# A change to a kernel

A Trainium2 kernel in raw Bass. Each change is traced through the code before it is run; then its result is given, and at the end why.

## The inputs

From the reference program:

~~~python
D_MODEL = 1024
BATCH = 1
SEQ = 2048
DEPTH = 1
N_META = 16
RWKV_WIDTH = D_MODEL // 2
HEAD_DIM = 64
RWKV_HEADS = RWKV_WIDTH // HEAD_DIM
W_LORA = 64
A_LORA = 64
G_LORA = 128
RWKV_PROJ = 3 * RWKV_WIDTH + W_LORA + A_LORA + G_LORA
RWKV_SPLITS = [RWKV_WIDTH, 2 * RWKV_WIDTH, 3 * RWKV_WIDTH, 3 * RWKV_WIDTH + W_LORA, 3 * RWKV_WIDTH + W_LORA + A_LORA]
GN_EPS = 64e-5
S5_WIDTH = D_MODEL // 2
S5_GROUP = 16
S5_GROUPS = S5_WIDTH // S5_GROUP
S5_STATE = 64
N_BRANCH = 2
PROJ_WIDTH = RWKV_PROJ + S5_WIDTH + N_BRANCH * D_MODEL
D_FF = 2816
CONV_W = 3
RMS_EPS = 1e-6
kernel_name = "rwkv7_s5_gated_hybrid_block"
~~~

The reference program's inputs, by name, type and shape:

~~~text
x: float32 [1, 2048, 1024]
meta_tokens: float32 [16, 1024]
norm_mix_pre: float32 [1, 1024]
norm_mix_post: float32 [1, 1024]
w_in: float32 [1, 1024, 4352]
rwkv_shift_mu: float32 [1, 1792]
rwkv_w0: float32 [1, 512]
rwkv_w_up: float32 [1, 64, 512]
rwkv_a0: float32 [1, 512]
rwkv_a_up: float32 [1, 64, 512]
rwkv_g_up: float32 [1, 128, 512]
rwkv_k_k: float32 [1, 512]
rwkv_k_a: float32 [1, 512]
rwkv_r_k: float32 [1, 8, 64]
rwkv_ln_gain: float32 [1, 512]
rwkv_ln_bias: float32 [1, 512]
rwkv_w_branch: float32 [1, 512, 1024]
s5_lambda_re: float32 [1, 32, 64]
s5_lambda_im: float32 [1, 32, 64]
s5_log_dt: float32 [1, 32]
s5_b_re: float32 [1, 32, 64, 16]
s5_b_im: float32 [1, 32, 64, 16]
s5_c_re: float32 [1, 32, 16, 64]
s5_c_im: float32 [1, 32, 16, 64]
s5_d: float32 [1, 512]
s5_w_glu: float32 [1, 512, 2048]
w_out: float32 [1, 1024, 1024]
norm_ffn_pre: float32 [1, 1024]
norm_ffn_post: float32 [1, 1024]
ffn_w_up: float32 [1, 1024, 5632]
ffn_conv_w: float32 [1, 3, 2816]
ffn_conv_b: float32 [1, 2816]
ffn_w_down: float32 [1, 2816, 1024]
~~~

## The kernel

This version passes the check below. Parts that the changes do not touch are left out, as marked.

~~~python
import math
from contextlib import ExitStack
import concourse.bass as bass
from concourse import mybir
F32 = mybir.dt.float32
F32R = mybir.dt.float32r
BF16 = mybir.dt.bfloat16
ALU = mybir.AluOpType
ACT = mybir.ActivationFunctionType
P = 128
D_MODEL, SEQ, N_META = 1024, 2048, 16
T = N_META + SEQ
KD = D_MODEL // P
SLOTS = 2
RMS_EPS, GN_EPS = 1e-6, 64e-5
RWKV_WIDTH, HEAD_DIM = D_MODEL // 2, 64
PAIRS = RWKV_WIDTH // P
RWKV_PROJ = 3 * RWKV_WIDTH + 256
CHUNK = 64
CHUNKS = -(-T // CHUNK)
ROLE_A, ROLE_B, ROLE_K, ROLE_R, ROLE_V = range(5)
S5_GROUPS, S5_GROUP, S5_STATE = 32, 16, 64
S5_CHUNK = P // S5_GROUP
S5_CHUNKS = T // S5_CHUNK
# ... lines 25 to 27 left out
TAB = tuple((sum(TAB_WIDTHS[:j]), n) for j, n in enumerate(TAB_WIDTHS))
# ... lines 29 to 33 left out
UP_COLS = 512
UP_ROW = 516
K4 = RWKV_WIDTH // P
N_BLOCKS = 6
N_TOK = T // N_BLOCKS
COLUMNS = (("mu", M_RWKV), ("w0", PAIRS), ("a0", PAIRS), ("k_k", PAIRS), ("k_a", PAIRS), ("r_k", PAIRS), ("ln_g", PAIRS),
# ... lines 40 to 45 stand in the diff
    for bits in (8, 10):
        unit = 2.0 ** (math.floor(math.log2(rest)) - bits + 1)
        parts.append(math.floor(rest / unit) * unit)
        rest -= parts[-1]
    return parts + [rest]
# ... lines 51 to 57 left out
def norm_in_projection(nc, name, sems, psum, src, gain_rows, x_hi, x_lo, weight, consts, w_tiles, mu, s5_small, s5_bc, s5_tab, s5_u, s5_y, rwkv_out, gate_out, ident, pre,
                       lora, cols, roles_out, bonus_out, g_out, chunk_decay, last_stored):
    (split_hi, split_lo, products_done, evacuated, difference_ready, mixed_ready, stored, pad_ready, s5_stored) = sems(name, [
        "split_hi", "split_lo", "products_done", "evacuated", "difference_ready", "mixed_ready",
        ("stored", 2), "pad_ready", ("s5_stored", 2)])
    (small_loaded, act_small, small_ready, setup_own, setup_done, toep_zeroed, bc_loaded, b_products, b_ready, out_products, out_built,
     in_products, in_built, cs_products, cs_built, rho_copied, kernel_done, kernel_copied, skip_made, kernel_ready, e_turned, e_ready, tab_stored) = sems(name + "_tab", [
# ... lines 65 to 67 left out
    (tab_loaded, u_loaded, starts_cleared, injected, driven, inject_used, summed, scanned, state_ready, y_done, y_ready, y_stored) = sems(name + "_scan", [
        ("tab_loaded", 2), ("u_loaded", 2), "starts_cleared", "injected", "driven", "inject_used", "summed", "scanned", "state_ready", "y_done", "y_ready",
        ("y_stored", 2)])
    rows_loaded, gain_loaded, squares_done, std_ready, rstd_ready, unit_ready, turned, hi_ready, lo_ready, eps_ready = sems(name + "_norm", [
        ("rows_loaded", 4), "gain_loaded", "squares_done", "std_ready", "rstd_ready", "unit_ready", "turned", "hi_ready", "lo_ready", "eps_ready"])
    consts_loaded, weight_loaded = sems(name + "_first", ["consts_loaded", "weight_loaded"])
    (ups_loaded, decay_low_loaded, gate_low_loaded, rk_loaded, v_loaded, row_stored, g_stored, bonus_stored, roles_stored) = sems(name + "_role_dma", [
# ... lines 75 to 96 left out
    with ExitStack() as ctx:
        sb = lambda n, shape, dt=F32: ctx.enter_context(nc.sbuf_tensor(f"{name}_{n}", shape, dt))
        w_hi = sb("w_hi", [P, SLOTS, KD, P], F32R)
        w_lo = sb("w_lo", [P, SLOTS, KD, P], F32R)
        built = ExitStack()
        sb = lambda n, shape, dt=F32: built.enter_context(nc.sbuf_tensor(f"{name}_{n}", shape, dt))
        mixed = sb("mixed", [P, SLOTS, T])
# ... lines 104 to 117 left out
        sb = lambda n, shape, dt=F32: ctx.enter_context(nc.sbuf_tensor(f"{name}_{n}", shape, dt))
# ... lines 119 to 146 left out
        unit, gains, _ = carve((3, D_MODEL), (D_MODEL,), (D_MODEL // 2,))
# ... lines 148 to 159 left out
        with nc.Block() as block:
            @block.sync
            def _(sp):
# ... lines 163 to 172 left out
        WIDTHS = (416, 416, 416, 408, 408)
        NB = len(WIDTHS)
        STARTS = [sum(WIDTHS[:n]) for n in range(NB)]
# ... lines 176 to 205 left out
        col = lambda key, j: cols[:, COL[key] + j:COL[key] + j + 1]
# ... lines 207 to 232 left out
        def _(sp):
# ... lines 234 to 400 left out
        def _(pe):
# ... lines 402 to 583 left out
        def _(act):
# ... lines 585 to 588 left out
            def split(m, v):
                if isinstance(m, int) and m >= TILES:
                    return
                act.wait_ge(weight_loaded, 16 * m + 16)
                act.wait_ge(products_done, SLOTS * NB + FIRST_PRODUCTS - 1 if isinstance(m, int) and m == SLOTS else (m + 1) * NB)
                nc.scalar.activation(w_hi[:, v], weight[:], ACT.Copy).then_inc(split_hi, 1)
# ... lines 595 to 770 left out
        def _(dve):
# ... lines 772 to 776 left out
            def split(m, v):
                if isinstance(m, int) and m >= TILES:
                    return
                dve.wait_ge(split_hi, m + 1)
                V.tensor_tensor(w_lo[:, v], weight[:], w_hi[:, v].bitcast(F32), ALU.subtract).then_inc(split_lo, 1)
# ... lines 782 to 914 left out
            def tables(k):
                gs = bass.ds(2 * k, TWO)
                mult, sub, add = ALU.mult, ALU.subtract, ALU.add
# ... lines 918 to 1069 left out
            def scan_begins():
# ... lines 1071 to 1074 left out
                V.tensor_scalar(one_less[:], cols[:, COL["k_a"]:COL["k_a"] + PAIRS], -1.0, 1.0, ALU.mult, ALU.add).then_inc(ones_ready, 1)
# ... lines 1076 to 1085 left out
                bonus_of(*odd)
                roles_of(*odd)
            tile_loop(dve, tile, scan_begins, gate_tile, tail)
    def store_last_y(sp, done):
        for a in range(C):
# ... lines 1091 to 1097 stand in the diff
    WIDE = LANES * S
    (masks_loaded, pre_loaded, a_loaded, r_loaded, cleared, main_cleared, late_cleared, eps_set, unit_begun, load_begun, hold_begun) = sems(name, [
        "masks_loaded", "pre_loaded", "a_loaded", "r_loaded", "cleared", "main_cleared", "late_cleared", "eps_set", "unit_begun", "load_begun", "hold_begun"])
    (grams_done, masked, q_init, toks_done, toks_ready, x1_turned, x1_ready, lx_done, q_ready, xq_done, x_ready, xt_turned, xt_ready, held) = sems(name + "_pre", [
# ... lines 1102 to 1110 stand in the diff
        pre = sb("pre", [P, 5, LANES, PAIRS, S])
        ar = sb("ar", [P, 2, PAIRS, WIDE])
        grams = sb("grams", [P, LANES, 3, PAIRS, S])
        grams_held = sb("grams_held", [P, LANES, 3, PAIRS, S])
        toks = sb("toks", [P, LANES, 4, PAIRS, HEAD_DIM])
        toks_held = sb("toks_held", [P, LANES, 3, PAIRS, HEAD_DIM])
        l_t = sb("l_t", [P, LANES, PAIRS, S])
        x = sb("x", [P, LANES, PAIRS, S])
        q = sb("q", [P, LANES, PAIRS, HALF])
        q_last = sb("q_last", [P, LANES + 1, PAIRS, S])
        x_t = sb("x_t", [P, LANES, PAIRS, S])
        x_held = sb("x_held", [P, LANES, PAIRS, S])
# ... lines 1123 to 1130 left out
        flat = sb("flat", [P, 2, PAIRS, WIDE])
        post = sb("post", [P, 2, PAIRS, WIDE])
        block = ctx.enter_context(nc.Block())
        LEVELS, FIRST_LEVELS = 5, 3
        BOTH = (0, 1)
# ... lines 1136 to 1140 left out
        col = lambda key, j: cols[:, COL[key] + j:COL[key] + j + 1]
# ... lines 1142 to 1147 left out
        split = lambda t: t.rearrange("p (b i) c -> p b (i c)", b=2)
        YT_BANKS, WUM_BANKS = 4, 6
        def unit(first, place=0):
# ... lines 1151 to 1177 left out
        def _(sp):
# ... lines 1179 to 1181 left out
            def load_pre(g, *roles):
                t0, n = tokens_of(g)
                for r in roles:
                    src = v_dram if r == ROLE_V else prep[r]
                    for lane in BOTH if n == WIDE else (1,):
                        n_l = min(n, S)
                        at_t = t0 + lane * S if n == WIDE else t0
                        sp.dma_start(pre[:, r, lane, :, S - n_l:S], src[:, :, bass.ds(at_t, n_l)].rearrange("j p t -> p j t")).then_inc(pre_loaded, 16)
            def load_main(g, *roles):
                t0, n = tokens_of(g)
                for r in roles:
                    q_, sem = (0, a_loaded) if r == ROLE_A else (1, r_loaded)
                    sp.dma_start(ar[:, q_, :, WIDE - n:WIDE], prep[r][:, :, bass.ds(t0, n)].rearrange("j p t -> p j t")).then_inc(sem, 16)
            def load_post(g):
                t0, n = tokens_of(g)
                for q_, src in enumerate((gate_dram, bonus_dram)):
                    sp.dma_start(post[:, q_, :, WIDE - n:WIDE], src[:, :, bass.ds(t0, n)].rearrange("j p t -> p j t")).then_inc(post_loaded, 16)
            def at_level(g, sem, l):
                sp.wait_ge(sem[0], LEVELS * (g - 1) + l + 1)
            def loads_of(g):
# ... lines 1202 to 1223 left out
                sp.wait_ge(scaled, g - 1)
                sp.sem_inc(load_begun, 1)
                load_post(g - 1)
# ... lines 1227 to 1231 left out
            store_last_y(sp, last_y_stored)
            sp.wait_ge(toks_done[1], 1)
            sp.wait_ge(last_roles_stored, 16)
            load_pre(1, *ALL_ROLES)
            sp.wait_ge(late_cleared, 1)
            load_post(0)
            sp.wait_ge(toks_done[1], 2)
# ... lines 1239 to 1243 left out
            with nc.Fori(0, GROUPS - 3, engines=(sp.engine,), hint_back_edge=True) as i:
                loads_of(i + 2)
            sp.wait_ge(w_done, 2 * GROUPS - 3)
            load_main(GROUPS - 1, ROLE_A)
            sp.wait_ge(y_state, 2 * GROUPS - 3)
            load_main(GROUPS - 1, ROLE_R)
# ... lines 1250 to 1258 stand in the diff
            half = (slice(0, S), slice(S, WIDE))
            QUADS = (((0, 0, 0), (1, 1, 1)), ((0, 0, 1), (1, 1, 0)), ((0, 1, 0), (1, 0, 1)), ((0, 1, 1), (1, 0, 0)))
            ALL = (0, 1, 2, 3)
            HEADS, SWAPPED = range(2)
            def begin():
# ... lines 1264 to 1268 left out
            def products(first, layout, parts, quads=ALL, place=0, across=False, begins=True, ends=True):
                for quad in quads:
                    for p, (in_layout, weights, moving) in enumerate(parts):
                        for b, i, h in QUADS[quad]:
                            inner = i if layout == HEADS else h
                            bank, at_ = (inner, b) if across or in_layout != layout else (b, inner)
                            at_ = place * WIDE + at_ * S
# ... lines 1276 to 1483 left out
        def _(dve):
# ... lines 1485 to 1512 left out
            def updates(n, lanes, l, last=LEVELS - 1):
                for lane in lanes:
                    at(dve, xq_done[lane], LEVELS, seen(n, lane), l + 1)
                    if l < last:
                        x_even = even(x[:, lane], l)
                        V.tensor_tensor(x_even, x_even, by_block(across(lane_unit(lane))[:, :, :, 0:HALF], l), ALU.add).then_inc(x_ready[lane], 1)
                    else:
                        done(dve, u_done, 1, u_before(n, lane))
                        V.tensor_tensor(split(x_held[:, lane]), split(x_t[:, lane]), lane_unit(lane), ALU.add).then_inc(x_ready[lane], 1)
            def state(c, v):
                at(dve, m_done, 1, c, 1)
                done(dve, y_done, 1, c)
                V.tensor_tensor(pairs_of(m[:, 1 - v]), pairs_of(m[:, v]), across(unit(WUM_BANKS)), ALU.add).then_inc(m_half, 1)
                at(dve, m_half, 1, c, 1)
                V.tensor_tensor(m[:, 1 - v], m[:, 1 - v], chunk_decay[:, :, bass.ds(c, 1)].broadcast_to([P, PAIRS, HEAD_DIM]), ALU.mult).then_inc(m_ready, 1)
            OWN = 5
            wide_stat = lambda n: stat[:, n, :].unsqueeze(2).broadcast_to([P, PAIRS, HEAD_DIM])
            def norm_mean(c):
                at(dve, y_ready, 1, c, 1)
                V.tensor_reduce(stat[:, 0, :], y[:], mybir.AxisListType.X, ALU.add).then_inc(norm_own, 1)
                at(dve, norm_own, OWN, c, 1)
                V.tensor_scalar(stat[:, 0, :], stat[:, 0, :], 1.0 / HEAD_DIM, None, ALU.mult).then_inc(norm_own, 1)
                at(dve, norm_own, OWN, c, 2)
                V.tensor_tensor(y[:], y[:], wide_stat(0), ALU.subtract).then_inc(norm_own, 1)
# ... lines 1537 to 1542 stand in the diff
                at(dve, norm_own, OWN, c, 5)
                at(dve, y_turned, 1, c, 1)
                V.tensor_tensor(y_unit[:], y[:], wide_stat(3), ALU.mult).then_inc(normed, 1)
            def step(g, mains, pres):
                n = g + 1
                has_a = 0 in mains
# ... lines 1549 to 1559 stand in the diff
                masks_of(n, 0)
                first_x(n, 0)
                masks_of(n, 1)
                first_x(n, 1)
                if has_a:
                    state(a, 1)
# ... lines 1566 to 1569 left out
                for l in range(LEVELS):
                    if l > 0:
                        products(n, pres, l)
                    if l == LEVELS - 1 and has_a:
                        norm_divide(a)
                    updates(n, pres, l)
# ... lines 1576 to 1593 left out
        def _(act):
            A = nc.scalar
# ... lines 1596 to 1602 left out
            def toks_out(n, lane):
# ... lines 1604 to 1606 left out
                A.activation(toks[:, lane].rearrange("p r (b i) c -> p b r (i c)", b=2),
                             psum[:, YT_BANKS:YT_BANKS + 2, :].rearrange("p b (r x) -> p b r x", r=4), ACT.Copy).then_inc(toks_ready[lane], 1)
            def x1_out(n, lane):
                at(act, x1_turned[lane], 1, seen(n, lane), 1)
                A.activation(split(x_t[:, lane]), lane_unit(lane), ACT.Copy).then_inc(x1_ready[lane], 1)
            def turned_x(n, lanes, l):
                for lane in lanes:
                    at(act, xt_turned[lane], LEVELS - 1, seen(n, lane), l + 1)
                    A.activation(split(x_t[:, lane]), lane_unit(lane), ACT.Copy).then_inc(xt_ready[lane], 1)
            def w_out(c):
                at(act, w_done, 1, c, 1)
                done(act, u_done, 1, c)
                A.activation(pairs_of(w[:]), across(unit(WUM_BANKS)), ACT.Copy).then_inc(w_ready, 1)
            def u_out(c):
                at(act, u_done, 1, c, 1)
                done(act, y_done, 1, c)
                A.activation(pairs_of(u[:]), across(unit(WUM_BANKS)), ACT.Copy).then_inc(u_ready, 1)
            def y_out_of(c):
                at(act, y_done, 1, c, 1)
                done(act, normed, 1, c)
                A.activation(pairs_of(y[:]), across(unit(YT_BANKS)), ACT.Copy).then_inc(y_ready, 1)
            def squares(c):
                at(act, norm_own, 5, c, 3)
                A.activation(y_sq[:], y[:], ACT.Square).then_inc(sq_ready, 1)
            def deviation(c):
                at(act, norm_own, 5, c, 4)
                A.activation(stat[:, 2, :], stat[:, 1, :], ACT.Sqrt, scale=1.0 / HEAD_DIM, bias=eps[:]).then_inc(std_done, 1)
            def y_flat_out(g, parity, lane):
                at(act, y_turned, 1, chunk_of(g, lane), 2)
                act.wait_ge(lo_ready, g + 1)
                A.activation(flat[:, parity, :, lane * S:(lane + 1) * S].rearrange("p (b i) c -> p b i c", b=2),
                             unit(YT_BANKS).rearrange("p b (i c) -> p b i c", i=2), ACT.Copy).then_inc(y_flat, 1)
            def affine(g, parity):
# ... lines 1640 to 1645 stand in the diff
            def step(g, parity, mains, pres):
                n, o = g + 1, 1 - parity
                has_a = 0 in mains
                a, b = chunk_of(g, 0), chunk_of(g, 1)
# ... lines 1650 to 1655 stand in the diff
                    y_out_of(a)
                    w_out(b)
                    y_flat_out(g - 1, o, 1)
                    u_out(b)
                    squares(a)
# ... lines 1661 to 1673 stand in the diff
                if has_a:
                    u_out(a)
                toks_out(n, 0)
                x1_out(n, 0)
                toks_out(n, 1)
# ... lines 1679 to 1683 left out
                turned_x(n, pres, 0)
                w_out(b)
                u_out(b)
                turned_x(n, pres, 1)
                if has_pb:
                    y_flat_out(g - 1, o, 1)
                if has_a:
                    squares(a)
                turned_x(n, pres, 2)
                if has_pb:
                    affine(g - 1, o)
# ... lines 1695 to 1713 left out
        def _(pool):
            G = nc.gpsimd
            G.memset(pre[:, 3:5, 1].rearrange("p r j t -> p r (j t)"), 0.0).then_inc(cleared, 1)
            G.memset(ar[:, :, :, S:WIDE].rearrange("p q j t -> p (q j) t"), 0.0).then_inc(main_cleared, 1)
            G.memset(m[:], 0.0).then_inc(m_ready, 1)
            G.memset(post[:].rearrange("p q j t -> p (q j t)"), 0.0).then_inc(late_cleared, 1)
            G.memset(flat[:, 0].rearrange("p j t -> p (j t)"), 0.0).then_inc(late_cleared, 1)
            pool.wait_ge(late_cleared, 2)
            def hold(n, lane):
                k = seen(n, lane)
                at(pool, masked[lane], MASKED, k, MASKED)
                done(pool, y_done, 1, y_before(n, lane))
                pool.sem_inc(hold_begun, 1)
                G.tensor_copy(grams_held[:, lane], grams[:, lane]).then_inc(held[lane], 1)
                at(pool, toks_ready[lane], 1, k, 1)
                pool.sem_inc(hold_begun, 1)
                G.tensor_copy(toks_held[:, lane], toks[:, lane, 0:3]).then_inc(held[lane], 1)
            y_before = lambda n, lane: 2 * n - 2 + lane
            def gained(g, parity):
                at_cols = bass.ds(g * WIDE, WIDE)
                y_g = flat[:, parity]
                pool.wait_ge(affine_ready, PAIRS * g + PAIRS)
                pool.wait_ge(post_loaded, 32 * g + 32)
                G.tensor_tensor(y_g, y_g, post[:, 1], ALU.add).then_inc(shifted, 1)
                pool.wait_ge(shifted, g + 1)
                G.tensor_tensor(y_g, y_g, post[:, 0], ALU.mult).then_inc(scaled, 1)
# ... lines 1740 to 1765 stand in the diff
    NEXT_SPLITS = {1: (0,), 2: (1, 2), 3: (3, 4), 4: (5, 6, 7)}
    NEXT_ACTS_AT = 3
    with ExitStack() as ctx:
        y_hi, y_lo, w_hi, w_lo, sig, mixed = buffers
        raw = (raw_own[:], mixed[:, 1, 0:K4 * N_TOK].rearrange("p (k t) -> p k t", k=K4))
        LAST = KD // 2 - 1
        WIDTHS = (416, 416, 416, 408, 408)
        NB = len(WIDTHS)
        STARTS = [sum(WIDTHS[:n]) for n in range(NB)]
# ... lines 1775 to 1779 left out
        def tile_loop(eng, body, first=0):
# ... lines 1781 to 1795 left out
        def _(sp):
# ... lines 1797 to 1805 left out
            def load_gate_b(m, h):
                cols = slice(h * (T // 2), (h + 1) * (T // 2))
# ... lines 1808 to 1851 left out
        def _(pe):
# ... lines 1853 to 1859 left out
            def tile(m, i, u):
                pe.wait_ge(split_hi, PIECES * m + 1)
                pe.wait_ge(split_lo, PIECES * m + 1)
                for n in range(NB):
                    pe.wait_ge(a_mixed, m * NB + n + NB - A_BANKS + 1)
                    cols = slice(a_first + STARTS[n], a_first + STARTS[n] + WIDTHS[n])
                    product(psum[:, a_bank(u, n), 0:WIDTHS[n]], u, 0,
                            lambda k: ((w_hi, ya_hi[:, k, cols]), (w_hi, ya_lo[:, k, cols]), (w_lo, ya_hi[:, k, cols]))).then_inc(a_done, 1)
                for n in range(NB):
                    cols = slice(STARTS[n], STARTS[n] + WIDTHS[n])
                    pe.wait_ge(act_split_lo, act_blocks(n) * K4)
                    pe.wait_ge(split_hi, PIECES * m + PIECES)
                    pe.wait_ge(split_lo, PIECES * m + PIECES)
                    for j in range(2):
                        if j == 0:
                            pe.wait_ge(sig_ready, m * NB + n + 2)
                        else:
                            pe.wait_ge(za_used, m * NB + n + 2)
                        product(psum[:, glu_bank(u, n, j), 0:WIDTHS[n]], u, 2 - j,
                                lambda k: ((w_hi, y_hi[:, k, cols]), (w_hi, y_lo[:, k, cols]), (w_lo, y_hi[:, k, cols]))).then_inc(glu_done, 1)
            tile_loop(pe, tile)
            pe.wait_ge(sig_ready, 3 + KD * NB - 1)
            pe.wait_ge(za_used, 3 + KD * NB - 1)
        @block.scalar
        def _(act):
            act.sem_inc(sig_ready, 3)
            def split(m, u):
                if isinstance(m, int) and m >= KD:
                    return
                act.wait_ge(weight_loaded, 16 * m + 16)
# ... lines 1890 to 1896 stand in the diff
                    nc.scalar.activation(by_place(y_hi, k, n), place_first(raw[n % 2][:, k, :]), ACT.Copy).then_inc(act_split_hi, 1)
            def tile(m, i, u):
                if isinstance(m, int) and m == 0:
                    for n in range(3):
                        split_activations(n)
                split(m + 1, 1 - u)
                for n in range(NB):
                    if isinstance(m, int) and m == 0 and n + 3 < N_BLOCKS:
                        split_activations(n + 3)
                    act.wait_ge(glu_done, ((m + SLOTS) * NB + n) * 2 + 1)
                    act.wait_ge(mixed_ready, m * NB + n + NB - 1)
                    nc.scalar.activation(sig[:, (u * NB + n) % 2, 0:WIDTHS[n]], psum[:, glu_bank(u, n, 0), 0:WIDTHS[n]], ACT.Sigmoid).then_inc(sig_ready, 1)
                    if isinstance(m, int) and m == KD - 1:
                        for k in NEXT_SPLITS.get(n, ()):
                            act.wait_ge(next_w_loaded[k], 16)
                            nc.scalar.activation(next_w_hi[:, k, :], next_w_raw[:, k, :], ACT.Copy).then_inc(next_w_hi_done, 1)
                        if n == NEXT_ACTS_AT:
                            act.wait_ge(next_first_loaded, 32)
                            nc.scalar.activation(next_a_hi[:, 0], next_a_raw, ACT.Copy).then_inc(next_acts_hi, 1)
# ... lines 1916 to 1919 left out
        def _(dve):
            dve.sem_inc(za_used, 3)
            dve.sem_inc(next_acts_lo, 1)
            dve.sem_inc(a_mixed, NB)
            dve.sem_inc(mixed_ready, NB)
            def split(m, u):
                if isinstance(m, int) and m >= KD:
                    return
# ... lines 1928 to 1934 stand in the diff
                    nc.vector.tensor_tensor(by_place(y_lo, k, n), place_first(raw[n % 2][:, k, :]), by_place(y_hi, k, n).bitcast(F32), ALU.subtract).then_inc(act_split_lo, 1)
            def tile(m, i, u):
                dve.wait_ge(stored[u], 16 * i + 16)
                dve.wait_ge(gate_a_loaded, 16 * m + 16)
                for n in range(NB):
                    cols = slice(STARTS[n], STARTS[n] + WIDTHS[n])
                    dve.wait_ge(a_done, (m + SLOTS) * NB + n + 1)
                    nc.vector.tensor_tensor(mixed[:, u, cols], psum[:, a_bank(u, n), 0:WIDTHS[n]], gate[:, 0, cols], ALU.mult).then_inc(a_mixed, 1)
                    if isinstance(m, int) and m == 0 and n < 3:
                        split_activations(n)
                split(m + 1, 1 - u)
                for n in range(NB):
                    cols = slice(STARTS[n], STARTS[n] + WIDTHS[n])
# ... lines 1948 to 1951 left out
                    dve.wait_ge(glu_done, ((m + SLOTS) * NB + n) * 2 + 2)
                    dve.wait_ge(sig_ready, q + 1 + 3)
                    nc.vector.tensor_tensor(sig[:, (u * NB + n) % 2, 0:WIDTHS[n]], psum[:, glu_bank(u, n, 1), 0:WIDTHS[n]], sig[:, (u * NB + n) % 2, 0:WIDTHS[n]], ALU.mult).then_inc(za_used, 1)
                    dve.wait_ge(za_used, q + 1 + 3)
                    nc.vector.tensor_tensor(sig[:, (u * NB + n) % 2, 0:WIDTHS[n]], sig[:, (u * NB + n) % 2, 0:WIDTHS[n]], gate[:, 1, cols], ALU.mult).then_inc(term_ready, 1)
                    dve.wait_ge(term_ready, q + 1)
                    dve.wait_ge(a_mixed, (m + 2) * NB)
                    nc.vector.tensor_tensor(mixed[:, u, cols], mixed[:, u, cols], sig[:, (u * NB + n) % 2, 0:WIDTHS[n]], ALU.add).then_inc(mixed_ready, 1)
                    if isinstance(m, int) and m == KD - 1:
                        for k in NEXT_SPLITS.get(n, ()):
                            dve.wait_ge(next_w_hi_done, k + 1)
                            nc.vector.tensor_tensor(next_w_lo[:, k, :], next_w_raw[:, k, :], next_w_hi[:, k, :].bitcast(F32), ALU.subtract).then_inc(next_w_lo_done, 1)
# ... lines 1964 to 1970 left out
def token_projection(nc, name, sems, psum, acts, first_col, w_dram, k_tiles, passes, gain, residual, out, out_first, meta_tile, next_norm=None, early=None, begun=None):
# ... lines 1972 to 1981 left out
    weight_loaded, k_done, acts_loaded, evacuated, rows_loaded, summed, \
        squares_done, std_ready, rstd_ready, scaled, finished, stored, gain_loaded, eps_ready, meta_loaded = sems(name, [
            ("weight_loaded", 0 if begun else passes * k_tiles), "k_done", "acts_loaded", "evacuated", ("rows_loaded", 2), "summed", "squares_done", "std_ready", "rstd_ready", "scaled", "finished",
# ... lines 1985 to 1987 left out
    with ExitStack() as ctx:
        sb = lambda n, shape, dt: ctx.enter_context(nc.sbuf_tensor(f"{name}_{n}", shape, dt))
        if begun:
            a_raw, w_hi, w_lo, a_hi, a_lo, rows, sums, gains, squares, stat, eps = operands
        else:
            a_raw, first_raw, early_acts, early_weight, late_stored = early
            w_hi = sb("w_hi", [P, k_tiles, D_MODEL], F32R)
            w_lo = sb("w_lo", [P, k_tiles, D_MODEL], F32R)
# ... lines 1996 to 2005 left out
        if next_norm:
            next_x, next_first, next_gain, ident, next_loads = next_norm
# ... lines 2008 to 2020 left out
        def tiles(eng, ahead, body, part, first=0, with_last=True):
# ... lines 2022 to 2043 left out
        def flat(ap):
            return ap.rearrange("p a b -> p (a b)")
        @block.sync
        def _(sp):
            for u in range(SLOTS):
                sp.sem_inc(stored[u], 16)
            def load_acts(part, r, n, token):
                if not (begun and isinstance(r, int) and r == 1):
                    sp.wait_ge(acts_lo, r + (part * TILES + 1))
                src = acts[part * k_tiles:(part + 1) * k_tiles, :, bass.ds(token + first_col, n)]
# ... lines 2054 to 2101 left out
            if next_norm:
                for u in range(SLOTS):
                    sp.sem_inc(next_stored[u], 16)
                ahead = list(next_loads)
# ... lines 2106 to 2134 left out
        def _(pe):
# ... lines 2136 to 2162 left out
        def _(act):
# ... lines 2164 to 2166 left out
            for part in range(passes):
                def split(s, r, u, i, n, token):
                    if n == P and early and isinstance(s, int) and s == 0:
                        act.wait_ge(early_acts, 16)
                    elif n == P:
                        act.wait_ge(acts_loaded, 16 * s)
                    else:
                        act.wait_ge(meta_loaded, 16)
                    act.wait_ge(k_done, s * k_tiles if not isinstance(s, int) or s > 1 else k_tiles)
                    nc.scalar.activation(a_hi[:, u, :, 0:n], (a_raw if n == P else a_meta)[:, :, 0:n], ACT.Copy).then_inc(acts_hi, 1)
# ... lines 2177 to 2220 left out
        def _(dve):
# ... lines 2222 to 2232 left out
            for part in range(passes):
                def split(s, r, u, i, n, token):
                    dve.wait_ge(acts_hi, s + 1)
                    nc.vector.tensor_tensor(a_lo[:, u, :, 0:n], (a_raw if n == P else a_meta)[:, :, 0:n], a_hi[:, u, :, 0:n].bitcast(F32), ALU.subtract).then_inc(acts_lo, 1)
# ... lines 2237 to 2297 left out
def ffn_up(nc, name, sems, psum, x_space, x_raw, w_raw, w_sets, x_rest, x_sums, conv_w, conv_b, hidden_out, ahead):
# ... lines 2299 to 2305 left out
    with ExitStack() as ctx:
        sb = lambda n, shape, dt=F32: ctx.enter_context(nc.sbuf_tensor(f"{name}_{n}", shape, dt))
        w_hi = sb("w_hi", [P, 7, K4, P], F32R)
        w_lo = sb("w_lo", [P, 7, K4, P], F32R)
# ... lines 2310 to 2319 left out
        END = EDGE + UP_COLS
# ... lines 2321 to 2368 left out
        def _(sp):
# ... lines 2370 to 2399 left out
            def store(phase, m, half, done, count):
                sp.wait_ge(b_used[half], count + 2)
                cols = slice(phase * 2 * UP_COLS, (phase + 1) * 2 * UP_COLS)
# ... lines 2403 to 2448 left out
        def _(pe):
            pe.sem_inc(c21_done, 3)
            pe.sem_inc(c12_done, 3)
            def pair(phase, m, first, last, extra):
                g, u0, n = pair_of(phase, m), units_before(phase, m), n_units(phase)
                for step in range(7):
                    for v, part, c0, c1 in units(phase):
# ... lines 2456 to 2458 left out
                        freed, count = ((c21_done, u + 1 - n + 3), (c12_done, u + 1 - n + 3), (p1_copied, u + 1), (u2_copied, u + 1),
                                        (u3_copied, u + 1), (c11_done, u + 1), (c22_done, u + 1))[step]
                        out = psum[:, bank, 0:c1 - c0]
                        cols = slice(c0 - first_column(phase), c1 - first_column(phase))
# ... lines 2463 to 2476 left out
        def _(act):
# ... lines 2478 to 2504 left out
            def last_tap(phase, m, half):
# ... lines 2506 to 2513 left out
                nc.scalar.activation(hidden[:, half], a_pre[:, half, EDGE:EDGE + 2 * UP_COLS], ACT.Identity, scale=conv_w[:, bass.ds(2 * m + half + 2 * M_FF, 1)],
                                     bias=conv_b[:, bass.ds(2 * m + half, 1)]).then_inc(tap_done, 1)
# ... lines 2516 to 2568 left out
        def _(dve):
# ... lines 2570 to 2594 left out
            def x_sum(op):
                raw = lambda quarter: raw_of(quarter)[:, :, 0:END]
# ... lines 2597 to 2618 left out
            def added(phase, m, step, part, into, half, copied, done):
# ... lines 2620 to 2712 left out
def hybrid_block(nc, ins, out):
    dram = lambda name, shape: nc.dram_tensor("scratch_" + name, shape, F32).ap()
    rwkv_proj = dram("rwkv_proj", [M_RWKV, P, T])
    gates = dram("gates", [M_GATE, P, T])
# ... lines 2717 to 2722 left out
    mixed = dram("mixed", [KD, P, T])
# ... lines 2724 to 2727 left out
    with ExitStack() as ctx:
        in_use = []
        def sems(prefix, names):
            def new(n):
                in_use.append(nc.alloc_semaphore(f"{prefix}_{n}"))
                return in_use[-1]
            return [new(n) if isinstance(n, str) else [new(f"{n[0]}{j}") for j in range(n[1])] for n in names]
        def stage_ends(carried=()):
            done = [sem for sem in in_use if sem not in carried]
            nc.clear_and_free_semaphores(done)
            in_use[:] = carried
            nc.all_engine_barrier()
        psum = ctx.enter_context(nc.psum_tensor("psum", [P, 8, 512], F32))
        cols_t = ctx.enter_context(nc.sbuf_tensor("cols_sb", [P, N_COLS], F32))
        ident_t = ctx.enter_context(nc.sbuf_tensor("ident_sb", [P, P], F32))
        decay_t = ctx.enter_context(nc.sbuf_tensor("chunk_decay", [P, PAIRS, CHUNKS], F32))
        cols, ident, decay = cols_t[:], ident_t[:], decay_t[:]
        def normed_part(name, stack):
            return stack.enter_context(nc.sbuf_tensor(name, [P, KD, T], F32R))
        last_roles_stored, last_y_stored = sems("prep_chunk", ["last_roles_stored", "last_y_stored"])
        with ExitStack() as both:
            pre = both.enter_context(nc.sbuf_tensor("proj_pre", [P, 2 + T], F32))
            with ExitStack() as inner:
                x_hi, x_lo = normed_part("x_hi", inner), normed_part("x_lo", inner)
                w_first = inner.enter_context(nc.sbuf_tensor("proj_weight", [P, KD, P], F32))
                store_last_y = norm_in_projection(
                    nc, "proj", sems, psum, ins["h0"], ins["mix_pre"], x_hi, x_lo, w_first, ((cols, ins["columns"]), (ident, ins["identity"])),
                    ins["w_in_tiles"], cols[:, COL["mu"]:COL["mu"] + M_RWKV], ins["s5_small"], ins["s5_bc"], s5_tab, s5_u, s5_y, rwkv_proj, gates, ident, pre,
                    ins["lora"], cols, roles, bonus, rwkv_gate, decay, last_roles_stored)
            stage_ends([last_roles_stored, last_y_stored])
        with ExitStack() as inner:
            before = 2 * CHUNK - N_META
            y_hi, y_lo = (inner.enter_context(nc.sbuf_tensor(n, [P, PAIRS, before + T], F32R, side="right")) for n in ("rwkv_y_hi", "rwkv_y_lo"))
# ... lines 2761 to 2773 stand in the diff
            with ExitStack() as inner:
                up_weight = inner.enter_context(nc.sbuf_tensor("up_weight", [P, 2, 2, KD, P], F32))
                first_set_loaded, = sems("mixout_up", ["first_set_loaded"])
                with ExitStack() as first:
                    x_first = [first.enter_context(nc.sbuf_tensor(f"up_x_first{n}", [P, K4, UP_ROW], F32))[:] for n in range(6)]
                    sb = lambda n, shape, dt=F32, side=None: first.enter_context(nc.sbuf_tensor(f"mixout_{n}", shape, dt, side=side))
                    with ExitStack() as raw:
                        out_w_raw = raw.enter_context(nc.sbuf_tensor("mixout_w_raw", [P, KD, D_MODEL], F32, side="right"))
                    out_w_lo = sb("w_lo", [P, KD, D_MODEL], F32R, "right")
                    out_w_hi = sb("w_hi", [P, KD, D_MODEL], F32R, "right")
                    out_rows, out_sums = (sb(n, [P, SLOTS, D_MODEL]) for n in ("rows", "sums"))
                    out_squares = sb("squares", [P, D_MODEL], BF16)
                    out_stat, out_eps = sb("stat", [P, SLOTS, 3]), sb("eps", [P, 1])
                    sb("space", [P, 16])
                    out_a_hi = sb("a_hi", [P, SLOTS, KD, P], F32R)
                    out_gains = sb("gains", [P, D_MODEL])
                    with ExitStack() as raw:
                        out_a_raw = raw.enter_context(nc.sbuf_tensor("mixout_a_raw", [P, KD, P], F32))
                    out_a_lo = sb("a_lo", [P, SLOTS, KD, P], F32R)
                    out_w_loaded, out_w_hi_done, out_w_lo_done, out_first_loaded, out_acts_hi, out_acts_lo = sems("mix_mixout", [
                        ("w_loaded", KD), "w_hi_done", "w_lo_done", "first_loaded", "acts_hi", "acts_lo"])
# ... lines 2795 to 2801 stand in the diff
                                         (h_normed, x_first, cols[:, COL["ffn_pre"]:COL["ffn_pre"] + KD], ident,
                                          tuple((up_weight[:, part], ins["w_up_sets"][0, part], first_set_loaded) for part in range(2))),
                                         begun=(block, (first_acts[:, 0:KD, :], out_w_hi, out_w_lo, out_a_hi, out_a_lo, out_rows, out_sums, out_gains, out_squares,
                                                        out_stat, out_eps), out_w_hi_done, out_w_lo_done, out_acts_hi, out_acts_lo, mix_banks_free))
                stage_ends([first_set_loaded])
                carried = sems("up_down", ["first_acts_loaded", "first_weight_loaded", "late_stored"])
# ... lines 2808 to 2810 left out
                with ExitStack() as raw:
                    for n in SLOTS_FIRST:
                        raw.enter_context(nc.sbuf_tensor(f"up_x_held{n}", [P, K4, UP_ROW], F32))
                    for n in SLOT_ORDER[6:]:
                        x_raw[n] = raw.enter_context(nc.sbuf_tensor(f"up_x_raw{n}", [P, K4, UP_ROW], F32))[:]
                x_space = {n: inner.enter_context(nc.sbuf_tensor(f"up_x{n}", [P, K4, UP_ROW], F32R))[:] for n in SLOT_ORDER}
                ffn_up(nc, "up", sems, psum, x_space, x_raw, up_weight, ins["w_up_sets"], h_normed, up_sums, cols[:, COL["conv_w"]:COL["conv_w"] + CONV_W * M_FF],
                       cols[:, COL["conv_b"]:COL["conv_b"] + M_FF], hidden, (first_set_loaded, first_acts, first_weight, ins["w_down"][0], *carried))
            stage_ends(carried)
            token_projection(nc, "down", sems, psum, hidden, 0, ins["w_down"], M_FF // 2, 2, ins["ffn_post"], h1, out, 0, False,
                             early=(first_acts, first_weight, *carried))
        stage_ends()
# ... lines 2823 to 2878 left out
~~~

## The check

Each version is built for the chip and then run in the instruction-level simulator with its race detector on. The run must end, and the outputs must be finite and agree with the reference within bounds. A version can fail by a data race, a semaphore race, a deadlock, NaN or inf, wrong values, a read of memory that it has not written, or a refusal by the build. The simulator fills memory that was never written with NaN and refuses most reads of bytes that still belong to an earlier tile.

## Change 1, to the kernel above

~~~diff
--- before.py
+++ after.py
@@ -40,6 +40,7 @@
            ("ln_b", PAIRS), ("ffn_pre", KD), ("conv_w", CONV_W * M_FF), ("conv_b", M_FF))
 COL = {name: sum(n for _, n in COLUMNS[:j]) for j, (name, _) in enumerate(COLUMNS)}
 N_COLS = sum(n for _, n in COLUMNS)
+CHUNK_SPACE = 17776
 ROUNDER = 1.5 * 2.0 ** 23
 def two_pi_parts():
     parts, rest = [], 2 * math.pi
@@ -1091,7 +1092,7 @@
             dst = s5_y[:, (G - 1) * H:G * H, a, :].rearrange("n h c -> h n c")
             sp.dma_start(dst, y_t[a * H:(a + 1) * H, 1, :].rearrange("h (n c) -> h n c", n=N_BLOCKS)).then_inc(done, 16)
     return store_last_y
-def rwkv_chunks(nc, name, sems, psum, prep, v_dram, chunk_decay, masks_dram, bonus_dram, gate_dram, cols, y_hi, y_lo, last_roles_stored, store_last_y, last_y_stored, ident, next_loads):
+def rwkv_chunks(nc, name, sems, psum, prep, v_dram, chunk_decay, masks_dram, bonus_dram, gate_dram, cols, y_hi, y_lo, last_roles_stored, store_last_y, last_y_stored, ident, next_loads, next_split):
     NC_, S = CHUNKS, CHUNK
     LANES, HALF = 2, S // 2
     GROUPS = (NC_ + 1) // LANES
@@ -1102,9 +1103,9 @@
         ("grams_done", LANES), ("masked", LANES), ("q_init", LANES), ("toks_done", LANES), ("toks_ready", LANES), ("x1_turned", LANES), ("x1_ready", LANES),
         ("lx_done", LANES), ("q_ready", LANES), ("xq_done", LANES), ("x_ready", LANES), ("xt_turned", LANES), ("xt_ready", LANES), ("held", LANES)])
     (w_values, w_done, w_ready, u_done, u_ready, m_done, m_half, m_ready, y_state, y_done, y_ready, norm_own, sq_ready, std_done, normed, y_turned, y_flat,
-     post_loaded, affine_ready, shifted, scaled, hi_ready, lo_ready) = sems(name + "_main", [
+     post_loaded, last_post_loaded, affine_ready, shifted, scaled, hi_ready, lo_ready) = sems(name + "_main", [
         "w_values", "w_done", "w_ready", "u_done", "u_ready", "m_done", "m_half", "m_ready", "y_state", "y_done", "y_ready", "norm_own", "sq_ready", "std_done", "normed",
-        "y_turned", "y_flat", "post_loaded", "affine_ready", "shifted", "scaled", "hi_ready", "lo_ready"])
+        "y_turned", "y_flat", "post_loaded", "last_post_loaded", "affine_ready", "shifted", "scaled", "hi_ready", "lo_ready"])
     with ExitStack() as ctx:
         sb = lambda n, shape, dt=F32: ctx.enter_context(nc.sbuf_tensor(f"{name}_{n}", shape, dt))
         masks = sb("masks", [P, 9, S])
@@ -1250,9 +1251,13 @@
             sp.wait_ge(last_y_stored, 16 * S5_CHUNK)
             for buffer, source, sem in next_loads:
                 sp.dma_start(buffer, source).then_inc(sem, 16)
-            for g in (GROUPS - 2, GROUPS - 1):
-                sp.wait_ge(scaled, g)
-                load_post(g)
+            sp.wait_ge(scaled, GROUPS - 2)
+            load_post(GROUPS - 2)
+            sp.wait_ge(toks_done[1], GROUPS)
+            for q_, src in enumerate((gate_dram, bonus_dram)):
+                for lane in BOTH:
+                    at_t = T - WIDE + lane * S
+                    sp.dma_start(pre[:, q_, lane], src[:, :, at_t:at_t + S].rearrange("j p t -> p j t")).then_inc(last_post_loaded, 16)
         @block.tensor
         def _(pe):
             T_ = nc.tensor
@@ -1537,6 +1542,15 @@
             def norm_squares(c):
                 at(dve, sq_ready, 1, c, 1)
                 V.tensor_reduce(stat[:, 1, :], y_sq[:], mybir.AxisListType.X, ALU.add).then_inc(norm_own, 1)
+            def gained(g, lane, y_g, added, factor, loaded, count):
+                dve.wait_ge(affine_ready, PAIRS * (g + lane) + PAIRS)
+                dve.wait_ge(loaded, count)
+                V.tensor_tensor(y_g, y_g, added, ALU.add).then_inc(shifted, 1)
+                dve.wait_ge(shifted, g + lane + 1)
+                V.tensor_tensor(y_g, y_g, factor, ALU.mult).then_inc(scaled, 1)
+            def low_part(g, lane, y_g, first, n):
+                dve.wait_ge(hi_ready, g + lane + 1)
+                V.tensor_tensor(y_lo[:, :, first:first + n], y_g, y_hi[:, :, first:first + n].bitcast(F32), ALU.subtract).then_inc(lo_ready, 1)
             def norm_divide(c):
                 at(dve, std_done, 1, c, 1)
                 V.reciprocal(stat[:, 3, :], stat[:, 2, :]).then_inc(norm_own, 1)
@@ -1549,11 +1563,22 @@
                 a, b = chunk_of(g, 0), chunk_of(g, 1)
                 has_pb = not isinstance(g, int) or g >= 1
                 if not pres:
+                    raw, hi, lo, _, hi_made, lo_made = next_split
+                    for n_, part in enumerate((slice(0, 1), slice(1, 3))):
+                        dve.wait_ge(hi_made, n_ + 1)
+                        V.tensor_tensor(lo[:, part], raw[:, part], hi[:, part].bitcast(F32), ALU.subtract).then_inc(lo_made, 1)
                     state(a, 1)
                     for c in (b - 2, a, b):
                         norm_mean(c)
                         norm_squares(c)
                         norm_divide(c)
+                    before = g * WIDE - WIDE
+                    gained(g - 1, 0, flat[:, 1], post[:, 1], post[:, 0], post_loaded, 32 * g)
+                    low_part(g - 1, 0, flat[:, 1], before, WIDE)
+                    for lane in BOTH:
+                        gained(g, lane, flat[:, 0, :, lane * S:(lane + 1) * S], pre[:, 1, lane], pre[:, 0, lane], last_post_loaded, 64)
+                    for lane in BOTH:
+                        low_part(g, lane, flat[:, 0, :, lane * S:(lane + 1) * S], g * WIDE + lane * S, S)
                     return
                 if has_pb:
                     norm_mean(b - 2)
@@ -1640,6 +1665,14 @@
                 act.wait_ge(y_flat, 2 * g + 2)
                 for j in range(PAIRS):
                     A.activation(flat[:, parity, j], flat[:, parity, j], ACT.Identity, bias=col("ln_b", j), scale=col("ln_g", j)).then_inc(affine_ready, 1)
+            def affine_of_lane(g, parity, lane):
+                act.wait_ge(y_flat, 2 * g + 1 + lane)
+                y_l = flat[:, parity, :, lane * S:(lane + 1) * S]
+                for j in range(PAIRS):
+                    A.activation(y_l[:, j], y_l[:, j], ACT.Identity, bias=col("ln_b", j), scale=col("ln_g", j)).then_inc(affine_ready, 1)
+            def high_of_lane(g, parity, lane):
+                act.wait_ge(scaled, g + 1 + lane)
+                A.activation(y_hi[:, :, g * WIDE + lane * S:g * WIDE + (lane + 1) * S], flat[:, parity, :, lane * S:(lane + 1) * S], ACT.Copy).then_inc(hi_ready, 1)
             def high_part(g, parity):
                 act.wait_ge(scaled, g + 1)
                 A.activation(y_hi[:, :, bass.ds(g * WIDE, WIDE)], flat[:, parity], ACT.Copy).then_inc(hi_ready, 1)
@@ -1650,6 +1683,10 @@
                 pb = b - 2
                 has_pb = not isinstance(g, int) or g >= 1
                 if not pres:
+                    raw, hi, _, loaded, hi_made, _ = next_split
+                    act.wait_ge(loaded, 16)
+                    for part in (slice(0, 1), slice(1, 3)):
+                        A.activation(hi[:, part], raw[:, part], ACT.Copy).then_inc(hi_made, 1)
                     u_out(a)
                     squares(pb)
                     deviation(pb)
@@ -1661,13 +1698,15 @@
                     deviation(a)
                     y_out_of(b)
                     affine(g - 1, o)
-                    y_flat_out(g, parity, 0)
                     squares(b)
                     deviation(b)
+                    y_flat_out(g, parity, 0)
+                    affine_of_lane(g, parity, 0)
                     high_part(g - 1, o)
                     y_flat_out(g, parity, 1)
-                    affine(g, parity)
-                    high_part(g, parity)
+                    affine_of_lane(g, parity, 1)
+                    high_of_lane(g, parity, 0)
+                    high_of_lane(g, parity, 1)
                     return
                 if has_pb:
                     squares(pb)
@@ -1740,26 +1779,26 @@
                 pool.wait_ge(hi_ready, g + 1)
                 G.tensor_tensor(y_lo[:, :, at_cols], y_g, y_hi[:, :, at_cols].bitcast(F32), ALU.subtract).then_inc(lo_ready, 1)
             def step(g, parity, mains, pres):
-                if pres:
-                    hold(g + 1, 0)
+                if not pres:
+                    return
+                hold(g + 1, 0)
                 if not isinstance(g, int) or g >= 1:
                     gained(g - 1, 1 - parity)
-                if pres:
-                    hold(g + 1, 1)
-                else:
-                    gained(g, parity)
+                hold(g + 1, 1)
             hold(0, 1)
             pairs_of_groups(pool, step)
-def mix_buffers(nc, name):
+def mix_buffers(nc, name, w_hi, w_lo):
     with ExitStack() as ctx:
         sb = lambda n, shape, dt: ctx.enter_context(nc.sbuf_tensor(f"{name}_{n}", shape, dt))
-        return (sb("y_hi", [P, K4, T], F32R), sb("y_lo", [P, K4, T], F32R), sb("w_hi", [P, SLOTS, 3, K4, P], F32R), sb("w_lo", [P, SLOTS, 3, K4, P], F32R),
-                sb("sig", [P, SLOTS, 416], F32), sb("mixed", [P, SLOTS, T], F32))
+        y_hi, y_lo, sig = sb("y_hi", [P, K4, T], F32R), sb("y_lo", [P, K4, T], F32R), sb("sig", [P, SLOTS, 416], F32)
+        sb("space", [P, CHUNK_SPACE - 2 * K4 * T - SLOTS * 416], F32)
+        sb("w_space", [P, 2, SLOTS, 3, K4, P], F32)
+        return y_hi, y_lo, w_hi, w_lo, sig, sb("mixed", [P, SLOTS, T], F32)
 def branch_mix(nc, block, name, sems, psum, buffers, ya_hi, ya_lo, a_first, yb_dram, w_tiles, gates, mix_out, weight, gate, raw_own, weight_loaded, gate_a_loaded,
-               act_loaded, ahead):
-    act_split_hi, act_split_lo, split_hi, split_lo, a_done, glu_done, a_mixed, sig_ready, za_used, \
+               act_loaded, split_hi, split_lo, ahead):
+    act_split_hi, act_split_lo, a_done, glu_done, a_mixed, sig_ready, za_used, \
         term_ready, mixed_ready, gate_b_loaded, stored, front_stored = sems(name, [
-            "act_split_hi", "act_split_lo", "split_hi", "split_lo", "a_done", "glu_done", "a_mixed", "sig_ready", "za_used",
+            "act_split_hi", "act_split_lo", "a_done", "glu_done", "a_mixed", "sig_ready", "za_used",
             "term_ready", "mixed_ready", ("gate_b_loaded", 2), ("stored", 2), "front_stored"])
     next_w_raw, next_w_hi, next_w_lo, next_w, next_a_raw, next_a_hi, next_a_lo, next_first, \
         next_w_loaded, next_w_hi_done, next_w_lo_done, next_first_loaded, next_acts_hi, next_acts_lo = ahead
@@ -1890,7 +1929,6 @@
                 act.wait_ge(glu_done, (m + 1) * 2 * NB)
                 for (_, hi), (_, raw_part) in zip(pieces(w_hi[:, u]), pieces(weight)):
                     nc.scalar.activation(hi, raw_part, ACT.Copy).then_inc(split_hi, 1)
-            split(0, 0)
             def split_activations(n):
                 act.wait_ge(act_loaded[n % 2], 16 * (n // 2) + 16)
                 for k in range(K4):
@@ -1928,7 +1966,6 @@
                 for (j, lo), (_, hi), (_, raw_part) in zip(pieces(w_lo[:, u]), pieces(w_hi[:, u]), pieces(weight)):
                     dve.wait_ge(split_hi, PIECES * m + j + 1)
                     nc.vector.tensor_tensor(lo, raw_part, hi.bitcast(F32), ALU.subtract).then_inc(split_lo, 1)
-            split(0, 0)
             def split_activations(n):
                 for k in range(K4):
                     dve.wait_ge(act_split_hi, n * K4 + k + 1)
@@ -2761,13 +2798,18 @@
             mix_weight = inner.enter_context(nc.sbuf_tensor("mix_weight", [P, 3, K4, P], F32))
             mix_gate = inner.enter_context(nc.sbuf_tensor("mix_gate", [P, 2, T], F32))
             mix_raw = inner.enter_context(nc.sbuf_tensor("mix_raw", [P, K4, N_TOK], F32))
-            mix_weight_loaded, mix_gate_loaded, mix_acts_loaded = sems("chunk_mix", ["weight_loaded", "gate_a_loaded", ("act_loaded", 2)])
+            with ExitStack() as ahead:
+                ahead.enter_context(nc.sbuf_tensor("chunk_space", [P, CHUNK_SPACE], F32))
+                mix_w_hi, mix_w_lo = (ahead.enter_context(nc.sbuf_tensor(n, [P, SLOTS, 3, K4, P], F32R)) for n in ("mix_w_hi", "mix_w_lo"))
+            mix_weight_loaded, mix_gate_loaded, mix_acts_loaded, mix_split_hi, mix_split_lo = sems("chunk_mix", [
+                "weight_loaded", "gate_a_loaded", ("act_loaded", 2), "split_hi", "split_lo"])
             rwkv_chunks(nc, "chunk", sems, psum, roles, rwkv_proj[2 + 2 * PAIRS:2 + 3 * PAIRS], decay, ins["chunk_masks"], bonus, rwkv_gate, cols, y_hi, y_lo, last_roles_stored, store_last_y, last_y_stored, ident,
                         ((mix_weight[:], ins["w_mix_tiles"][0], mix_weight_loaded),
                          (mix_raw[:], s5_y[0].rearrange("(k p) a c -> p k (a c)", p=P), mix_acts_loaded[0]),
-                         (mix_gate[:, 0, :], gates[0], mix_gate_loaded)))
-            stage_ends([mix_weight_loaded, mix_gate_loaded, *mix_acts_loaded])
-            mix = mix_buffers(nc, "mix")
+                         (mix_gate[:, 0, :], gates[0], mix_gate_loaded)),
+                        (mix_weight, mix_w_hi[:, 0], mix_w_lo[:, 0], mix_weight_loaded, mix_split_hi, mix_split_lo))
+            stage_ends([mix_weight_loaded, mix_gate_loaded, *mix_acts_loaded, mix_split_hi, mix_split_lo])
+            mix = mix_buffers(nc, "mix", mix_w_hi, mix_w_lo)
         with ExitStack() as both:
             first_acts = both.enter_context(nc.sbuf_tensor("down_a_raw", [P, M_FF // 2, P], F32))
             first_weight = both.enter_context(nc.sbuf_tensor("down_first_raw", [P, D_MODEL], F32))
@@ -2795,7 +2837,7 @@
                     with nc.Block() as block:
                         mix_banks_free = branch_mix(
                             nc, block, "mix", sems, psum, mix, y_hi, y_lo, before, s5_y, ins["w_mix_tiles"], gates, mixed, mix_weight, mix_gate, mix_raw,
-                            mix_weight_loaded, mix_gate_loaded, mix_acts_loaded,
+                            mix_weight_loaded, mix_gate_loaded, mix_acts_loaded, mix_split_hi, mix_split_lo,
                             (out_w_raw[:], out_w_hi[:], out_w_lo[:], ins["w_out"], out_a_raw[:], out_a_hi[:], out_a_lo[:], N_META,
                              out_w_loaded, out_w_hi_done, out_w_lo_done, out_first_loaded, out_acts_hi, out_acts_lo))
                         token_projection(nc, "mixout", sems, psum, mixed, N_META, ins["w_out"], KD, 1, ins["mix_post"], ins["h0"], h1, N_META, True,
~~~

### Trace

1. Hunks in order.
 - `CHUNK_SPACE = 17776` (fp32 columns).
 - `rwkv_chunks` gains `next_split` and the semaphore `last_post_loaded`.
 - SP: `load_post(15)` stays. Gate and bonus of group 16 go by four DMAs into `pre[:, 0:2, lane]`.
 - DVE: `gained` and `low_part` are added. In the last step it splits `mix_weight`, then finishes groups 15 and 16.
 - ACT: `affine_of_lane` and `high_of_lane` are added, the weight split opens the last step, and `y_flat_out(g, parity, 0)` moves behind `deviation(b)`.
 - Pool: its last step is empty.
 - `mix_buffers`: the order becomes y_hi, y_lo, sig, space, w_space, mixed. w_hi and w_lo come from outside.
 - `branch_mix`: the split semaphores come from outside, and both `split(0, 0)` calls are removed.
 - `hybrid_block`: a `chunk_space` placeholder, `mix_w_hi/lo`, and five carried semaphores.

2. Group arithmetic. T = 2064, CHUNKS = 33, GROUPS = 17. `before` = 112, so y_hi has 2176 = 17*128 columns. Group 16 holds tokens 1936..2063, and `T - WIDE + lane * S` gives 1936 and 2000. The destination `pre[:, q_, lane]` is [128, 4, 64], the shape of the source.

3. Can the new DMAs overwrite `pre` too early? SP waits `toks_done[1] >= 17`. The value 1 releases `load_pre(1, *ALL_ROLES)` after n = 0, so 17 is n = 16, the last one. PE matmuls complete in program order, which the Trainium skill's tensor engine page states. The PE body is left out, but the n = 0 line uses the same release for every role.

4. Counts of the tail.
 - Pool handles groups 0..14, so `shifted` and `scaled` reach 15. SP waits `scaled >= 15`, then loads post for 15. `post_loaded` becomes 32*16 = 512, and DVE waits 32*g = 512. That wait also orders DVE's increments of `shifted` and `scaled` behind Pool's.
 - DVE group 15: affine 64, shifted 16, scaled 16. Group 16: lanes wait affine 68 and 72, shifted 17 and 18, `last_post_loaded` 4*16 = 64.
 - ACT: `affine_of_lane` waits y_flat 33 and 34, `high_of_lane` waits scaled 17 and 18, `low_part` waits hi_ready 16, 17, 18. All agree.

5. Is there a cycle in the tail? ACT runs `deviation(b)`, `y_flat_out(16,0)`, `affine_of_lane(16,0)`, `high_part(15)` (scaled 16), `y_flat_out(16,1)`, lane 1 affine, then the two high parts. DVE runs `norm_divide(b)`, `gained(15)`, `low_part(15)` (hi_ready 16), `gained(16,0)`, `gained(16,1)`, then the low parts. `gained(15)` needs only affine 64, issued earlier by ACT, and every later wait of one list on the other points backward. The moved `y_flat_out` stands behind `squares(b)` and `deviation(b)`, which need `norm_mean(b)` and so `y_ready` of b, given by the earlier `y_out_of(b)`. No cycle appears on the printed lines.

6. Can DVE's increment of `lo_ready` meet ACT's `lo_ready >= 17` in `y_flat_out(16,0)`? DVE's first one needs hi_ready 16 from `high_part(15)`, which ACT issues after that wait. Closed by the order of those two calls.

7. Weight split. SP loads `mix_weight` (+16) and ACT waits `loaded, 16`, writing [128,1,4,128] and [128,2,4,128]. DVE waits 1 and 2. Both semaphores are excluded from the clear and keep the value 2. `PIECES` is left out; PE's separate waits for piece 0 and for all pieces fit two pieces.

8. Does the chunk stage reach into `mix_w_hi`? In fp32 columns, the printed buffers are masks 576, pre 2560, ar 1024, grams and held 3072, toks 2048, toks_held 1536, l_t, x, x_t, x_held 2048, q 256, q_last 768, flat and post 2048. The sum is 15936. That leaves 1840 for the omitted w, u, m, y, y_sq, y_unit, stat and eps. At 256 each, with m 512, the first six take 1792, leaving 48 for stat and eps. It is tight and plausible, but the lines are left out.

9. Space in the mix stage. cols 138, ident 128, decay 132 pad to about 408 columns. mix_weight, mix_gate and mix_raw take 1536 + 4128 + 1376, ending at 7448. Then 17776 + 6144 + 4128 ends at 35496. The right side holds 17408 below about 53200 (about 208 KiB), so it begins at about 35800. The total is 52904 columns = 211616 bytes against about 212,800. It fits.

10. The mix buffers outlive their scope: `mix_buffers` returns after its ExitStack closes, and the `mixout` tensors are then allocated over them. Which bytes coincide? From 408: first_acts 1408 to 1816, first_weight to 2840, up_weight 4096 to 6936, six x_first of 2064 to 19320, rows and sums 4096 to 23416, squares (bf16) to 23928, stat and eps (32-byte padding) to 23944, `space` 16 to 23960. Then `a_hi` is 23960..26008, gains to 27032, and `a_raw` 27032..28056, with `a_lo` starting on the same bytes.

11. The old mix layout: y_hi 7448..15704, y_lo ..23960, w_hi ..27032, w_lo ..30104, sig, mixed. So `a_hi[:, 0]` (1024 columns) lay in w_hi slot 0, and `a_raw` in w_lo slot 0. Both are idle during tile 7, which uses slot 1.

12. The new layout: sig is 23960..24792 (slot 0 to 24376), space to 25224, w_hi slot 0 to 26760, w_hi slot 1 26760..28296, w_lo to 31368, mixed to 35496. No hunk moves the `mixout` tensors. So `a_hi[:, 0]`, 23960..24984, now covers both sig slots, and `a_raw`, 27032..28056, lies inside w_hi slot 1. A few columns of error in padding cannot undo overlaps this large, since both layouts start from the same base.

13. Is the write to `a_hi` ordered with the sig reads? Tile 7 has u = 1, so at n = 3 the sig slot is (5+3)%2 = 0. ACT writes the sigmoid there (`.then_inc(sig_ready, 1)`). Then at `if n == NEXT_ACTS_AT:` it waits only `next_first_loaded, 32` and issues `nc.scalar.activation(next_a_hi[:, 0], next_a_raw, ACT.Copy)`. DVE, after `sig_ready`, reads and rewrites sig slot 0 with the product, reads it for the gate, and reads it again for `mixed`. No ACT wait on `za_used`, `term_ready` or a later `mixed_ready` stands before the copy; the next `mixed_ready` wait belongs to n = 4. The printed lines leave the ACT write and the DVE accesses unordered.

14. `next_a_raw` must have landed before that copy, so its DMA writes 27032..28056 by n = 3 of tile 7. PE still reads w_hi slot 1 for the n = 4 glu products. SP's release line is left out, but the load must finish before ACT's n = 3 copy, and ACT's n = 4 sigmoid follows it, so nothing printed puts it behind PE's last reads. The second overlap is likewise a conflict, and either one would also damage values.

15. Weighing. The chunk tail's counts close. The failure is the stale overlay: moving sig and the weights inside the mix region leaves `mixout`'s early activations over live bytes. Deadlock is not indicated, and the race detector should report unordered accesses before any output comparison shows wrong values. The forecast is a data race in SBUF in the last tile of the branch mix.

Verdict before the run: it fails with a data race (chance of passing: 6 in 100).

### Result

The version failed with a data race.

~~~text
RaceCondition: Single-core race (core 0)
WRITE(mixout_a_raw) without proper synchronization with prior op READ(mix_w_hi) which is PE instruction #12064, but this WRITE is only synchronized with PE instructions through #12038. The current op is SDMA packets on HWDGE queue of SP (qSPDynamicHW) engines 0,1,2,3,4,5,6,7,8,9,10,11,12,13,14,15 (#1126 on engine 0).
Prior Instruction I-10006 :  PE Matmult out=[dt.float32@psum_set:[[4096, 128], [1, 416]]] in=[dt.float32r@mix_y_lo_set+416:[[8256, 128], [1, 416]], dt.float32r@mix_w_hi_set+2560:[[3072, 128], [1, 128]]] start_tensor_calc=False stop_tensor_calc=False tile_size=(128, 128) tile_position=(0, 0) 
Current Instruction I-9200 :  SP DMACopy wait:S[mix_stored1]>=64 out=[dt.float32@mixout_a_raw_set:[[1024, 128], [128, 7], [1, 128]]] in=[dt.float32@scratch_mixed_set+16:[[2064, 128], [264192, 7], [1, 128]]] queue=qSPDynamicHW mode=Copy oob_is_err=True cce_op=AluOpType.bypass single_packet=False ant_dge_precooked=True  update:S[mix_mixout_first_loaded]+=16
~~~

## Trying a fix

Steps 12 and 14 found this fault: `mixout_a_raw`, columns 27032 to 28056, lies inside slot 1 of `mix_w_hi`, whose read at +2560 covers 27784 to 27912. The SP load waits for `mix_stored1` but is ordered only through PE #12038, not #12064. Step 13's overlap of `a_hi[:, 0]` with `sig` has the same cause. The repair must put both early slots back over idle weight slots, and one placeholder does that.

~~~diff
--- before.py
+++ after.py
@@ -2827,5 +2827,5 @@
                     out_squares = sb("squares", [P, D_MODEL], BF16)
                     out_stat, out_eps = sb("stat", [P, SLOTS, 3]), sb("eps", [P, 1])
-                    sb("space", [P, 16])
+                    sb("space", [P, 16 + CHUNK_SPACE - 2 * K4 * T])
                     out_a_hi = sb("a_hi", [P, SLOTS, KD, P], F32R)
                     out_gains = sb("gains", [P, D_MODEL])
~~~

The weights moved up by 17776 - 16512 = 1264 columns, and the placeholder grows by the same. `a_hi` then starts at 25224 with `w_hi`, and `a_raw` and `a_lo` at 28296 with `w_lo`; their slots 0 are idle in tile 7. The new end, 30344, stays below about 36800, where the right side begins. Buffers in left-out lines behind `a_lo` may now meet `mixed`, and the run has not yet compared the chunk tail's values. Both risks look small. Chance of passing: 86 in 100.

The patched version passed the check.

The pass confirms that the larger placeholder removes the reported race and that nothing it had hidden fails in the simulator; the patched version was not run on a chip. It cures the fault by placement and adds no wait. The try's "must" is too strong: other idle bytes could also serve (not run). It gives up 1264 fp32 columns of left space and keeps the whole change. The pass also answers the forecast's guess about buffers in left-out lines behind `a_lo`. No run tested the `sig` overlap alone.

## Why change 1 failed

The deciding rule, from the message, is that a write must be synchronized with prior reads of its bytes. In the passing kernel no wait on the last matmuls was needed for this load, because `a_raw` lay over `w_lo` slot 0, idle in tile 7.

A chip could be harmed too (not run): the Trainium skill's SBUF page gives DMA its own ports, and by the message no wait holds the load back until the matmuls are done with the weights.

The trace in hindsight. The forecast was right. Steps 10 to 12 decided it, and step 14 named the reported buffers. It gave the n = 4 products as its example; the message shows n = 1, j = 0 (likely of tile 7), and the first of the two loads covers 896 columns.

False: step 1, "five carried semaphores": five names, but `("act_loaded", 2)` makes six. Step 5, "`gained(15)` needs only affine 64": it also waits for `post_loaded` 512, as step 4 says.

Steps 3, 5, 7 and 8 rested partly on left-out lines, among them the starting value of `lo_ready`; the patched version's pass settles those doubts for the simulator. Step 13's second fault, `a_hi[:, 0]` over `sig`, is likely real, not run separately. The patched version lacks it: `sig` ends at 24792, `a_hi` starts at 25224.

To carry over. When a change moves or reorders buffers whose bytes a later allocation reuses while they are still in use, recompute both layouts in columns and check each early write against the slot live at that time.
